# A change to a kernel

A Trainium2 kernel in raw Bass. Each change is traced through the code before it is run; then its result is given, and at the end why.

## The inputs

From the reference program:

~~~python
D_MODEL = 1024
BATCH = 1
SEQ = 256
DEPTH = 2
CHUNK = 64
Q_BLOCK = 128
P_DIM = 256
MLA_HEADS = 8
MLA_NOPE = 64
MLA_ROPE = 32
MLA_V = 64
Q_LORA = 256
KV_LORA = 256
ROPE_BASE = 10000.0
SB_HEADS = 8
SB_DIM = 64
FOX_HEADS = 16
FOX_DIM = 64
D_FF = ((-(-8 * D_MODEL // 3)) + 255) // 256 * 256
DEEPNORM_ALPHA = (2.0 * DEPTH) ** 0.25
DEEPNORM_BETA = (8.0 * DEPTH) ** -0.25
N_EVEN = (DEPTH + 1) // 2
N_ODD = DEPTH // 2
IN_A = Q_LORA + KV_LORA + MLA_ROPE
IN_B = 3 * SB_HEADS * SB_DIM
IN_C = 3 * FOX_HEADS * FOX_DIM + FOX_HEADS
MIX_A = MLA_HEADS * MLA_V + SB_HEADS * SB_DIM
MIX_C = FOX_HEADS * FOX_DIM
DEPTH_2 = 1
D_MIX = D_MODEL
RET_HEADS = 4
RET_DK = 128
RET_DV = 128
RET_CHUNK = 128
NSA_HEADS = 8
NSA_KV_GROUPS = 2
NSA_HPG = NSA_HEADS // NSA_KV_GROUPS
NSA_DH = 64
CMP_LEN = 32
CMP_STRIDE = 16
CMP_HID = 256
SEL_BLOCK = 64
SEL_TOPN = 16
WINDOW = 512
FORCED_SCORE = 1e9
ROPE_THETA = 10000.0
PEER_HEADS = 8
PEER_NKEYS = 128
PEER_TOPK = 16
PEER_DQ = 256
def setup_inputs(seed=0):
    out = dict(first_inputs(seed))
    for name, value in second_inputs(seed + 1).items():
        if name != "x":
            out[name + "_2"] = value
    return out
def setup_inputs(seed=0):
    import zlib
    import numpy as np
    out = dict(_drawn_inputs(seed))
    spreads = {}
    factors = {'a_q_norm': 8.0,
     'a_kv_norm': 8.0,
     'ple_b_gate': 8.0,
     'b_ada_2': 3.448,
     'g_norm_mix_2': 8.0,
     'pe_cmp_k_2': 8.0,
     'pe_cmp_v_2': 8.0,
     'w_cmp_k1_2': 3.569,
     'b_cmp_k1_2': 8.0,
     'w_cmp_k2_2': 3.546,
     'b_cmp_v1_2': 40.966,
     'g_norm_ffn_2': 7.647,
     'g_norm_final_2': 7.789}
    for name, (base, spread) in spreads.items():
        noise = np.random.default_rng([zlib.crc32(name.encode()), seed]).standard_normal(out[name].shape)
        drawn = base * np.exp(spread * noise) if base else spread * noise
        out[name] = __import__('jax').numpy.asarray(drawn.astype(out[name].dtype))
    for name, factor in factors.items():
        out[name] = (out[name] * factor).astype(out[name].dtype)
    return out
~~~

## The kernel

This version passes the check below. Parts that the changes do not touch are left out, as marked.

~~~python
from contextlib import ExitStack
import numpy as np
import concourse.bass as bass
from concourse import mybir
F32 = mybir.dt.float32
F32R = mybir.dt.float32r
U32 = mybir.dt.uint32
ALU = mybir.AluOpType
ACT = mybir.ActivationFunctionType
AX = mybir.AxisListType
ENG = mybir.EngineType
P = 128
S = 256
NT = S // P
D = 1024
KD = D // P
HALF = 512
# ... lines 18 to 20 left out
NH = 8
DH = 64
FOXH = 16
# ... lines 24 to 27 left out
NCB = (S - 32) // 16 + 1
CMPH = 256
NE = 128
PH = 8
TOPK = 16
FIRST = 36
TB = 4
# ... lines 35 to 37 left out
AHEAD = 3
BODY = 2 * RING
PIECE = 1024
# ... lines 41 to 60 left out
class Lane:
    def __init__(self, nc, engine, name):
        self.e, self.sem, self.n, self.seen = engine, nc.alloc_semaphore(f"{name}_done"), 0, {}
    def did(self, instruction):
        instruction.then_inc(self.sem, 1)
        self.n += 1
        return (self.sem, self.n)
    def wait(self, *results):
        for r in results:
            if r is None:
                continue
            sem, value = r
            if self.seen.get(id(sem), 0) < value:
                self.e.wait_ge(sem, value)
                self.seen[id(sem)] = value
def build(nc, a, out):
# ... lines 77 to 79 left out
    T, C, V, G = pe.e, act.e, dve.e, pool.e
    lanes = (pe, act, dve, pool)
    base = ExitStack()
# ... lines 83 to 87 left out
    def sb(stack, name, shape, dt=F32):
        return stack.enter_context(nc.sbuf_tensor(name, shape, dt))
    def load(engine, dst, src, name):
        sem = nc.alloc_semaphore(f"ld_{name}")
        engine.dma_start(dst, src).then_inc(sem, 16)
        return (sem, 16)
    bank = [base.enter_context(nc.psum_tensor(f"bank{i}", [P, HALF], F32))[:, :] for i in range(8)]
# ... lines 95 to 97 left out
    xh = sb(base, "xh", [P, KD, S], F32R)
    xl = sb(base, "xl", [P, KD, S], F32R)
    ring = [sb(base, f"ring{i}", [P, PIECE]) for i in range(RING)]
    wh = [sb(base, f"wh{i}", [P, PIECE], F32R) for i in range(AHEAD)]
    wl = [sb(base, f"wl{i}", [P, PIECE], F32R) for i in range(AHEAD)]
    mod = sb(base, "mod", [P, 6 * KD])
    gains = sb(base, "gains", [P, 2 * KD])
    nhalf = sb(base, "nhalf", [P, 4])
# ... lines 106 to 108 left out
    def vcol(name, k=0, n=1):
        return vec[:, VEC[name][0] + k:VEC[name][0] + k + n]
# ... lines 111 to 114 left out
    s_low = nc.alloc_semaphore("piece_low")
    s_used = nc.alloc_semaphore("piece_used")
    def load_piece(slot, q):
        src = stream[bass.ds(q, 1)].rearrange("a p n -> (a p) n")
# ... lines 119 to 121 left out
    with sp.Fori(1, pieces // RING) as i:
        for u in range(RING):
            sp.wait_ge(s_low, RING * i + (u - RING + 1))
            load_piece(u, RING * i + u)
    for q in range(pieces - pieces % RING, pieces):
        sp.wait_ge(s_low, q - RING + 1)
# ... lines 128 to 131 left out
    def split_high(q, i=None):
        s, rounds = (0, 0) if i is None else (i * BODY, i * (BODY // RING))
        slot = q % RING
        C.wait_ge(landed[slot], rounds * 16 + 16 * (q // RING + 1))
        if q >= AHEAD:
            C.wait_ge(s_used, s + (q - AHEAD + 1))
        C.activation(wh[q % AHEAD][:, :], ring[slot][:, :], ACT.Copy).then_inc(s_high, 1)
    def split_low(q, i=None, low=V):
        s = 0 if i is None else i * BODY
        slot = q % RING
        low.wait_ge(s_high, s + (q + 1))
        low.tensor_tensor(wl[q % AHEAD][:, :], ring[slot][:, :], wh[q % AHEAD][:, :],
                          ALU.subtract).then_inc(s_low, 1)
    def split(q, i=None, low=V):
        split_high(q, i)
        split_low(q, i, low)
    def piece_ops(q, s, products):
# ... lines 149 to 162 stand in the diff
        return range(held["from"], pos["q"])
    def issued():
# ... lines 165 to 170 left out
    def mm3(o, left, right, start, stop):
        T.matmul(o, left[0], right[0], start=start, stop=False, skip_group_check=True)
        T.matmul(o, left[0], right[1], start=False, stop=False, skip_group_check=True)
        return T.matmul(o, left[1], right[0], start=False, stop=stop, skip_group_check=True)
    operand = {"ready": []}
    def need_x(k):
# ... lines 177 to 183 stand in the diff
                need(k)
            for a_, b_ in ((0, 0), (0, 1), (1, 0), (1, 1)):
                t, kk = (a_, b_) if by_token else (b_, a_)
                k, ts, cs = ks[kk], slice(t * P, (t + 1) * P), slice(kk * HALF, (kk + 1) * HALF)
                last = mm3(dst[t], (left[0][:, k, ts], left[1][:, k, ts]), (h[:, cs], l[:, cs]), k == 0, k == nk - 1)
# ... lines 189 to 195 stand in the diff
        if width == HALF:
            for j in range(nk // 2):
                done = two_k(dst, j, nk, left, need_x if left[0] is xh else need, hold and 2 * j + 2 == nk,
                             by_token and 2 * j + 2 == nk)
            return done
        def products(h, l):
            for k in range(nk):
                for t in range(NT):
                    ts = slice(t * P, (t + 1) * P)
                    last = mm3(dst[t], (left[0][:, k, ts], left[1][:, k, ts]),
                               (h[:, k * width:(k + 1) * width], l[:, k * width:(k + 1) * width]), k == 0, k == nk - 1)
            return last
        return step(products)
    def feature_piece(dst, low=V):
        def products(h, l):
            for k in range(KD):
                need_x(k)
                last = mm3(dst, (h[:, k * P:(k + 1) * P], l[:, k * P:(k + 1) * P]),
                           (xh[:, k, :], xl[:, k, :]), k == 0, k == KD - 1)
            return last
        return step(products, low)
    ada = {"next": None, "turn": 0, "every": 2}
    def ada_step():
        ada["turn"] += 1
        if ada["every"] and ada["turn"] % ada["every"] == 0:
            ada_now()
    def ada_now():
# ... lines 223 to 225 left out
        if n < 6 * KD:
            act.wait(ada["done"][n - 2] if n >= 2 else None)
# ... lines 228 to 232 left out
            ada["done"].append(dve.did(V.tensor_tensor_reduce(
                out=t[:, :], in0=t[:, :], in1=ada["silu_c"][:, :], scale=1.0, scalar=0.0,
                op0=ALU.mult, op1=ALU.add, accum_out=mod[:, m:m + 1])))
# ... lines 236 to 264 left out
                operand["ready"].append(dve.did(V.tensor_tensor(xl[:, 2 * i:2 * i + 2, :], src, xh[:, 2 * i:2 * i + 2, :],
                                                                ALU.subtract)))
# ... lines 267 to 276 left out
    def name(s):
        uid[0] += 1
        return f"{s}_{uid[0]}"
    def residual_half(z, st, g, t, y, src):
        V.wait_ge(*y)
        gs = slice(g * HALF, (g + 1) * HALF)
# ... lines 283 to 285 left out
    def token_scale(st, t, stats_done):
# ... lines 287 to 290 left out
        G.wait_ge(*e)
        return pool.did(G.tensor_tensor(ln_rstd[:, t:t + 1], ln_var[:, t:t + 1], nhalf[:, 0:1], ALU.pow))
    def layer_norm(z, st, first, y, src, turn_banks, g, b, lows, meanwhile=None):
# ... lines 294 to 297 left out
        s1 = residual_half(z, st, 1, 1, y, src[1])
# ... lines 299 to 303 left out
        V.wait_ge(*r1)
        n1 = []
# ... lines 306 to 313 stand in the diff
        V.wait_ge(*m)
        return dve.did(V.tensor_tensor(x[:, t, gs], x[:, t, gs], rows[:, r + 1, gs], ALU.add))
    def rope(dst, src, cos, sin, h, d, scope_tiles, ready, free=None):
# ... lines 317 to 319 left out
        s1 = sin[:, 0:hd].unsqueeze(1).broadcast_to([P, h, hd])
# ... lines 321 to 323 left out
        dve.wait(*ready, free)
# ... lines 325 to 336 left out
    def values_T(o, w, v, first=True, last=True):
# ... lines 338 to 341 left out
    def deliver(j, b, done):
        src = b[:, :].rearrange("p (a t) -> p a t", a=2)
        act.wait(done)
        hi = act.did(C.activation(xh[:, 2 * j:2 * j + 2, :], src, ACT.Copy))
        dve.wait(hi)
        operand["ready"][j] = dve.did(V.tensor_tensor(xl[:, 2 * j:2 * j + 2, :], src, xh[:, 2 * j:2 * j + 2, :],
                                                      ALU.subtract))
    def softmax_stream(units, mask, scale, scores, turns, outs, taken, give, masked, fill, opened=None, closing=None):
        n = name("ss")
        scope = ExitStack()
# ... lines 352 to 358 left out
        for st in range(len(units) + 3):
# ... lines 360 to 420 left out
    def pair_turn(dst, src, ready, banks, scale=1.0):
        done = {}
# ... lines 423 to 444 left out
    ada["sem"] = [nc.alloc_semaphore(f"ada_landed{i}") for i in range(2)]
    ada["silu_c"] = sb(layers, "silu_c", [P, D])
    ada["done"] = []
    xt_f = sb(layers, "x_feature_major", [P, KD, S])
# ... lines 449 to 458 left out
        hi = act.did(C.activation(xh[:, js, :], xt_f[:, js, :], ACT.Copy))
        dve.wait(hi)
        operand["ready"].append(dve.did(V.tensor_tensor(xl[:, js, :], xt_f[:, js, :], xh[:, js, :], ALU.subtract)))
# ... lines 462 to 470 left out
    later = {}
    def mixer_a():
        scope = ExitStack()
        sbv = sb(scope, "sb_v", [P, NT, HALF])
        va = sb(scope, "va", [P, NT, HALF])
        qT = sb(scope, "qa_T", [P, NH, S])
        kT = sb(scope, "ka_T", [P, NH, S])
# ... lines 478 to 482 left out
        heads_scope, scope = scope, ExitStack()
# ... lines 484 to 486 left out
        ss = sb(scope, "c_ss", [P, 2 * NT])
        sv = sb(scope, "c_sv", [P, 2 * NT])
# ... lines 489 to 549 left out
        hi = act.did(C.activation(ch[:, :, :], cT, ACT.Copy))
# ... lines 551 to 620 left out
        mixed, masked, scored, spz, cum, left, weighed, valued = {}, {}, {}, {}, {}, {}, {}, {}
        zb = [bank[5], bank[6]]
        def give(j, b, done):
            deliver(j, b, done)
            return operand["ready"][j]
# ... lines 626 to 652 left out
        def fill(st):
            ada_step()
            if st < NH:
                pe.wait(left.get(st - 2))
# ... lines 657 to 672 left out
    def mixer_c(st, norm):
        scope = ExitStack()
        qT = sb(scope, "foxq_T", [P, FOXH, S])
        kT = sb(scope, "foxk_T", [P, FOXH, S])
        vv = sb(scope, "fox_v", [P, NT, D])
        fz = sb(scope, "fox_f", [FOXH, S])
        fa = sb(scope, "fox_a", [FOXH, S])
        fe = sb(scope, "fox_e", [FOXH, S])
# ... lines 681 to 697 stand in the diff
        cu = dve.did(V.tensor_tensor_scan(fcum[:, :], fone[:, :], fz[:, :], 0.0, ALU.mult, ALU.add))
        V.wait_ge(*cu)
# ... lines 700 to 763 stand in the diff
                out_piece(1, st - 16)
        units = [(h, qT[0:DH + 1, h, :], kT[0:DH + 1, h, :], [vv[:, s, h * DH:(h + 1) * DH] for s in range(2)],
# ... lines 766 to 779 left out
    def ffn(st, scope, layer):
        hh = sb(scope, f"h_high{layer}", [P, KF, S], F32R)
        hl = sb(scope, f"h_low{layer}", [P, KF, S], F32R)
        sg = [sb(scope, f"silu{layer}_{i}", [P, S]) for i in range(3)]
        hf = [sb(scope, f"h_full{layer}_{i}", [P, S]) for i in range(3)]
# ... lines 785 to 790 stand in the diff
            q = q0 + 2 * u
            ga, gb = bank[u % 3], bank[3 + u % 3]
            for piece, g in ((0, ga), (1, gb)):
                if piece == 0:
                    if i is not None or u >= 3:
                        T.wait_ge(s_gate, 3 * n3 + 3 * (u - 3) + 1 if i is not None else 3 * (u - 3) + 1)
                def products(h, l, g=g):
                    for k in range(KD):
                        if i is None:
                            need_x(k)
# ... lines 801 to 807 stand in the diff
                    if i is not None or u >= 3:
                        C.wait_ge(s_gate, 3 * n3 + 3 * (u - 3) + 1)
                    C.activation(sg[u % 3][:, :], ga[:, 0:S], ACT.Silu).then_inc(s_silu, 1)
            V.wait_ge(s_used, s + (q + 2))
# ... lines 812 to 819 left out
            V.tensor_tensor(lrow, hf[u % 3][:, :], hrow, ALU.subtract).then_inc(s_gate, 1)
# ... lines 821 to 825 left out
        for u in range(9):
            tile(u, None)
            if u < 4:
                xd = x_block(u % 2, u // 2, 0)
# ... lines 830 to 834 left out
            else:
# ... lines 836 to 841 stand in the diff
        for u in range(3 * (KF // 3), KF):
# ... lines 843 to 851 left out
        if layer == 1:
            while ada["next"] <= 6 * KD:
                ada_now()
            V.wait_ge(*ada["done"][-1])
# ... lines 856 to 858 left out
            V.scalar_tensor_tensor(gains[:, KD:2 * KD], mod[:, 4 * KD:5 * KD], 1.0, vcol("g_ffn", 0, KD), ALU.add, ALU.mult)
        y = project((hh, hl), KF, sums[2:4], need=gated_in, hold=True, by_token=True)
        return first_token["done"], y, sums, (phh, pll, p_ready)
    GATES, PROJS = ([bank[3], bank[5]], [bank[6], bank[7]]), ([bank[0], bank[2]], [bank[1], bank[4]])
    LAST = [bank[0], bank[2], bank[6], bank[7]]
    def ple_product(g, p_in):
        phh, pll, p_ready = p_in
        pe.wait(p_ready)
        return two_k(PROJS[g], 0, 2, (phh, pll), no_need, hold=True, by_token=g == 1)
    def ple(scope, layer, p_in, product0, ss):
        u = sb(scope, f"ple_u{layer}", [P, NT, D])
        sig, done, ready = {}, {}, []
        def gate_sum(g, t, y):
            gs = slice(g * HALF, (g + 1) * HALF)
            V.wait_ge(*y)
# ... lines 874 to 884 stand in the diff
            gs = slice(g * HALF, (g + 1) * HALF)
            C.wait_ge(*done[t, g])
            return act.did(C.activation(z[:, t, gs], x[:, t, gs], ACT.Square, accum_out=ss[:, t, g:g + 1]))
        def turn_half(g):
            out = []
            for t in range(NT):
                T.wait_ge(*done[max(t, 1 - g), g])
                for k in range(4):
                    last = T.transpose(LAST[2 * g + k // 2][:, (k % 2) * S + t * P:(k % 2) * S + (t + 1) * P],
                                       x[:, t, (4 * g + k) * P:(4 * g + k + 1) * P], ident)
                    if t == 1 and k % 2:
                        out.append(pe.did(last))
            return out
        def split_half(g, turned):
            his = []
            for j in range(2):
                src = LAST[2 * g + j][:, :].rearrange("p (a t) -> p a t", a=2)
                js = slice(4 * g + 2 * j, 4 * g + 2 * j + 2)
                C.wait_ge(*turned[j])
                his.append(act.did(C.activation(xh[:, js, :], src, ACT.Copy)))
            for j in range(2):
                src = LAST[2 * g + j][:, :].rearrange("p (a t) -> p a t", a=2)
# ... lines 907 to 934 stand in the diff
            split_high(held["from"] + 1 + AHEAD)
            split_half(1, turn_half(1))
            operand["ready"] = ready
            for q in held_pieces():
# ... lines 939 to 961 stand in the diff
            mixer_a()
# ... lines 963 to 971 left out
        scope = ExitStack()
        st = sb(scope, f"stats{layer}", [P, NT, 2, 6])
        first, y, sums, p_in = ffn(st, scope, layer)
        product = {}
        def meanwhile():
            product["ple"] = ple_product(0, p_in)
        if layer == 1:
            dve.wait(later["rows23"], later["rows4"])
# ... lines 980 to 1005 stand in the diff
        V.wait_ge(*r[1])
        n1 = []
        for gs in (slice(0, HALF), slice(HALF, D)):
# ... lines 1009 to 1013 left out
    def diagonals(dg, col):
        for k in range(KD):
            d_ = dve.did(V.tensor_scalar(dg[:, k, :], ident, mod[:, col + k:col + k + 1], None, ALU.mult))
        return d_
    def row_of(row, dg, ready):
        T.wait_ge(*ready)
# ... lines 1020 to 1022 left out
        b = pe.did(last)
        act.wait(b)
# ... lines 1025 to 1031 stand in the diff
    scope = ExitStack()
# ... lines 1033 to 1039 stand in the diff
    rot = [sb(inner, f"rotated{i}", [P, NT, QC]) for i in range(4)]
    rv = sb(inner, "rv", [P, NT, HALF])
    rg = sb(inner, "rg", [P, NT, HALF])
    rmix = sb(inner, "ret_mix", [P, NT, HALF])
# ... lines 1044 to 1051 left out
    kT = {n: sb(inner, f"kT_{n}", [P, 2, S]) for n in kdup}
    att = [sb(inner, f"ret_w{h}", [P, 384]) for h in range(RH)]
    mh = sb(inner, "mix2_h", [P, KD, S], F32R)
    ml = sb(inner, "mix2_l", [P, KD, S], F32R)
# ... lines 1056 to 1078 left out
    G.memset(kc_pair[:, :, :, :], 0.0)
    G.memset(pc_[:, :, :, :], 0.0)
# ... lines 1081 to 1087 stand in the diff
                need(k)
            for n_ in range(8):
                t, kk = (n_ // 4, n_ % 4) if by_token else (n_ % 2, n_ // 2)
                k, ts, cs = k0 + kk, slice(t * P, (t + 1) * P), slice(kk * QC, (kk + 1) * QC)
                dst = b[t][:, 0:QC] if two_banks else b[:, t * QC:(t + 1) * QC]
                last = mm3(dst, (left[0][:, k, ts], left[1][:, k, ts]), (h[:, cs], l[:, cs]),
                           k == 0 and (t == 0 or two_banks), k == KD - 1)
# ... lines 1095 to 1101 stand in the diff
    def by_token(b):
        return b[:, :].rearrange("p (t c) -> p t c", t=NT)
    def rope_quarter(n, b, h, d, kind, y):
        hd = d // 2
        src = by_token(b)[:, :, 0:h * d].rearrange("p t (h d) -> p t h d", h=h)
# ... lines 1107 to 1110 left out
        dve.wait(added.get("last"))
# ... lines 1112 to 1115 left out
        G.wait_ge(*read[n])
        return ta, tb
    def rotated_quarter(n, b, h, d, kind, y, r, free=None):
        rope_quarter(n, b, h, d, kind, y)
        pool.wait(free)
        added[n] = added["last"] = pool.did(G.tensor_tensor(rot[r][:, :, :].rearrange("p t c -> p (t c)"), rtab[0][:, :],
                                                            rtab[1][:, :], ALU.add))
    def turn_quarter(n, r, b, dst, free):
        pe.wait(added[n], free)
        for kk in range(2):
# ... lines 1126 to 1130 left out
    def turn_key(n, b, ready, free):
        pe.wait(ready, free)
# ... lines 1133 to 1166 left out
    ga1, ga1_done = row_of(ga1_row, row_diag, dg1)
# ... lines 1168 to 1199 left out
        last = T.transpose(bank[5][:, S + t * 32:S + t * 32 + 3 * NH], gt_f[:, t * P:(t + 1) * P], ident[0:3 * NH, 0:3 * NH])
# ... lines 1201 to 1207 left out
    split_mix, masked, cmp_in, copied, decayed = {}, {}, {}, {}, {}
    def give(j, b, done):
        src = b[:, :].rearrange("p (a t) -> p a t", a=2)
        C.wait_ge(*done)
        hi = act.did(C.activation(mh[:, 2 * j:2 * j + 2, :], src, ACT.Copy))
        V.wait_ge(*hi)
        split_mix[j] = dve.did(V.tensor_tensor(ml[:, 2 * j:2 * j + 2, :], src, mh[:, 2 * j:2 * j + 2, :], ALU.subtract))
        return split_mix[j]
# ... lines 1216 to 1218 left out
        def products(h, l):
            for kk in range(4):
                k = 4 * i + kk
                cs = slice(kk * CMPH, (kk + 1) * CMPH)
                last = mm3(b[0:2 * NCB, 0:CMPH], (whole[n][:, k, :, :].rearrange("p g c -> p (g c)"),
                                                   whole_l[n][:, k, :, :].rearrange("p g c -> p (g c)")),
                           (h[:, cs], l[:, cs]), k == 0, k == 15)
            return last
# ... lines 1227 to 1266 left out
        for odd in range(2):
# ... lines 1268 to 1277 left out
        s_ = pe.did(last)
# ... lines 1279 to 1285 left out
        d_ = dve.did(V.tensor_reduce(cmx[:, :, :], sc_[:, :, :, :], AX.X, ALU.max))
# ... lines 1287 to 1299 left out
        d_ = dve.did(V.tensor_reduce(csm[:, :, :], pc_[:, :, :, :], AX.X, ALU.add))
# ... lines 1301 to 1344 left out
    def ret_stats():
# ... lines 1346 to 1350 left out
        V.wait_ge(*d_)
# ... lines 1352 to 1354 left out
        V.wait_ge(*d_)
        e = dve.did(V.tensor_scalar(rvr[:, :], rmv[:, :, :, 1].rearrange("p t h -> p (t h)"), 1e-6, None, ALU.add))
        G.wait_ge(*e)
        copied["rstd"] = pool.did(G.tensor_tensor(rrs[:, :], rvr[:, :], nh8[:, :], ALU.pow))
    def ret_norm():
        V.wait_ge(*copied["rstd"])
# ... lines 1361 to 1366 left out
    def ret_gate(c):
        gs = slice(c * QC, (c + 1) * QC)
        V.wait_ge(*copied[f"rg{c}"])
        V.wait_ge(*copied["norm", c])
        copied["gated", c] = dve.did(V.tensor_tensor(rmix[:, :, gs], rmix[:, :, gs], rg[:, :, gs], ALU.mult))
    def ret_turn(c):
        b = bank[5 + c]
        T.wait_ge(*copied["gated", c])
        for kk in range(2):
# ... lines 1376 to 1379 left out
    def copied_out(n, dst, c, kind, b, y):
        C.wait_ge(*y)
# ... lines 1382 to 1390 stand in the diff
            turn_quarter("rq0", 2, bank[6], rqT[:, 0:2, :], read["rq0"])
        elif st == 1:
# ... lines 1393 to 1453 left out
        elif st == 13:
            copied_out("rg0", rg, 0, ACT.Silu, bank[7], product["rg0"])
            ret_stats()
            pe.wait(copied["rg0"])
# ... lines 1458 to 1480 left out
    dve.wait(gd)
    stream_scope = softmax_stream(units, cst("causal"), DH ** -0.5, bank[0:2], bank[2:4], [bank[4]], {},
# ... lines 1483 to 1514 stand in the diff
    peer = ExitStack()
    WA = sb(peer, "weighted", [P, NE, S])
# ... lines 1517 to 1540 left out
    moved, scored, copied = {}, {}, {}
    for st in range(2 * PH + 1):
# ... lines 1543 to 1561 left out
        copied[ph] = act.did(C.activation(sc1[ph % 2], b2[:, 0:S].rearrange("p (t n) -> p t n", t=NT), ACT.Copy))
# ... lines 1563 to 1575 left out
    q0 = pos["q"]
    pe.wait(*copied.values())
    def down(q, s, u, n, first=False):
        if not first:
            T.wait_ge(s_gelu, n + (u - 2))
        def products(h, l):
            for k in range(KD):
                last = mm3(bank[4 + u % 3][:, 0:S], (h[:, k * P:(k + 1) * P], l[:, k * P:(k + 1) * P]),
                           (xh[:, k, :], xl[:, k, :]), k == 0, k == KD - 1)
            return last
# ... lines 1586 to 1600 left out
    TV = carve(NT, PH, TOPK)
# ... lines 1602 to 1627 left out
        s1 = dve.did(V.tensor_tensor(Wt[:, t, :, :], TV[:, t, :, :], TV[:, t, :, 0:1].broadcast_to([P, PH, TOPK]),
                                     ALU.subtract))
# ... lines 1630 to 1663 left out
    scope = ExitStack()
# ... lines 1665 to 1704 left out
        hi = FIRST + g + 1
        dst = WA[:, 0:hi, TB * g:TB * g + TB]
# ... lines 1707 to 1762 left out
    def weigh(q, s, u, n, first=False):
# ... lines 1764 to 1779 left out
        def products(h, l):
            for t in range(NT):
                ts = slice(t * P, (t + 1) * P)
                for g in range(2):
                    gs = slice(g * HALF, (g + 1) * HALF)
                    last = mm3(bank[2 * g + t][:, :], (wah[u % 3][:, ts], wal[u % 3][:, ts]), (h[:, gs], l[:, gs]),
                               plain and u == 0, plain and u == NE - 1)
            return last
# ... lines 1788 to 1793 left out
        weigh(q, s, u, n, first=i is None and u < 3)
# ... lines 1795 to 1841 left out
    ss, sv, rr = WA[:, 8, 0:NT], WA[:, 9, 0:NT], WA[:, 10, 0:NT]
# ... lines 1843 to 1876 left out
        both = lambda v: v.reshape(NT, P, d).transpose(1, 0, 2).reshape(P, NT * d)
# ... lines 1878 to 1898 left out
def two_tiles(w):
    k, n = w.shape
    return w.reshape(k // 256, 2, P, n // HALF, HALF).transpose(3, 0, 2, 1, 4).reshape(-1, P, PIECE)
def four_tiles(w):
    return w.reshape(-1, 4, P, 256).transpose(0, 2, 1, 3).reshape(-1, P, PIECE)
def quarters(w):
    return np.concatenate([four_tiles(w[:, c:c + 256]) for c in range(0, w.shape[1], 256)])
def eight_tiles(w):
    w = np.pad(w, ((0, 0), (0, -w.shape[1] % P)))
    return w.reshape(KD, P, -1, P).transpose(2, 1, 0, 3).reshape(-1, P, PIECE)
def between(a, b):
    return np.stack([a, b], 1).reshape(-1, P, PIECE)
# ... lines 1911 to 1919 stand in the diff
    uq = g["a_w_uq"][0].reshape(256, NH, QKD)
# ... lines 1921 to 1979 left out
~~~

## The check

Each version is built for the chip and then run in the instruction-level simulator with its race detector on. The run must end, and the outputs must be finite and agree with the reference within bounds. A version can fail by a data race, a semaphore race, a deadlock, NaN or inf, wrong values, a read of memory that it has not written, or a refusal by the build. The simulator fills memory that was never written with NaN and refuses most reads of bytes that still belong to an earlier tile.

## Change 1, to the kernel above

~~~diff
--- before.py
+++ after.py
@@ -149,14 +149,18 @@
         T.wait_ge(s_low, s + (q + 1))
         products(wh[q % AHEAD], wl[q % AHEAD]).then_inc(s_used, 1)
     held = {"from": None}
-    def step(products, low=V, hold=False):
+    def step(products, low=V, hold=False, meantime=None):
         q = pos["q"]
         piece_ops(q, 0, products)
         pos["q"] = q + 1
         if hold and held["from"] is None:
             held["from"] = q
         if held["from"] is None:
-            split(q + AHEAD, low=low)
+            split_high(q + AHEAD)
+        if meantime:
+            meantime((s_used, q + 1))
+        if held["from"] is None:
+            split_low(q + AHEAD, low=low)
             ada_step()
         return (s_used, q + 1)
     def held_pieces():
@@ -177,7 +181,7 @@
         if operand["ready"]:
             pe.wait(operand["ready"][k // 2])
     first_token = {}
-    def two_k(dst, j, nk, left, need, hold=False, by_token=False):
+    def two_k(dst, j, nk, left, need, hold=False, by_token=False, meantime=None):
         def products(h, l):
             ks = (2 * j, 2 * j + 1)
             for k in ks:
@@ -189,7 +193,7 @@
                 if by_token and t == 0 and kk == 1:
                     first_token["done"] = pe.did(last)
             return last
-        return step(products, hold=hold)
+        return step(products, hold=hold, meantime=meantime)
     def no_need(k):
         pass
     def project(left, nk, dst, width=HALF, need=no_need, hold=False, by_token=False):
@@ -306,8 +310,28 @@
         for gs in (slice(0, HALF), slice(HALF, D)):
             n1.append(dve.did(V.tensor_scalar(z[:, 1, gs], z[:, 1, gs], ln_mv[:, 1, 0:1], ln_rstd[:, 1:2],
                                               ALU.subtract, ALU.mult)))
+        if -1 in lows:
+            split_low(held["from"] + AHEAD)
+            split_high(held["from"] + 1 + AHEAD)
         turned = turn_halves(z, turn_banks, (n0, n0), n1)
         split_banks(turn_banks, turned, lambda k: vcol(g, k), lambda k: vcol(b, k), xt_f, lows)
+    rms = {"sv0": sb(base, "rms_sv0", [P, NT]), "sv": sb(base, "rms_sv", [P, NT]), "rr": sb(base, "rms_rr", [P, NT])}
+    def rms_begin(ss, n, squared):
+        sv0, src = rms["sv0"], ss[:, :, 0]
+        V.wait_ge(*squared)
+        if n > 1:
+            m = dve.did(V.tensor_reduce(sv0[:, :], ss[:, :, 0:n], AX.X, ALU.add))
+            V.wait_ge(*m)
+            src = sv0[:, :]
+        rms["first"] = dve.did(V.tensor_scalar(sv0[:, :], src, 1.0 / D, 1e-6, ALU.mult, ALU.add))
+        rms["powers"] = {}
+    def rms_token(ss, n, t, squared):
+        V.wait_ge(*rms["first"])
+        V.wait_ge(*squared)
+        e = dve.did(V.scalar_tensor_tensor(rms["sv"][:, t:t + 1], ss[:, t, n:n + 1], 1.0 / D, rms["sv0"][:, t:t + 1],
+                                           ALU.mult, ALU.add))
+        G.wait_ge(*e)
+        rms["powers"][t] = pool.did(G.tensor_tensor(rms["rr"][:, t:t + 1], rms["sv"][:, t:t + 1], nhalf[:, 0:1], ALU.pow))
     def x_block(t, g, r):
         gs = slice(g * HALF, (g + 1) * HALF)
         m = dve.did(V.tensor_tensor(x[:, t, gs], z[:, t, gs], rows[:, r, gs], ALU.mult))
@@ -681,17 +705,63 @@
         fone = sb(scope, "fox_one", [FOXH, S])
         fcum = sb(scope, "fox_cum", [FOXH, S])
         qone = pool.did(G.memset(qT[DH:DH + 1, :, :], 1.0))
+        copied = {}
+        mh = sb(scope, "fox_mix_h", [P, KD, S], F32R)
+        ml = sb(scope, "fox_mix_l", [P, KD, S], F32R)
+        mixed, masked, split_mix, emptied = {}, {}, {}, {}
+        QV = 256
+        def give(j, b, done):
+            src = b[:, :].rearrange("p (a t) -> p a t", a=2)
+            C.wait_ge(*done)
+            hi = act.did(C.activation(mh[:, 2 * j:2 * j + 2, :], src, ACT.Copy))
+            V.wait_ge(*hi)
+            return dve.did(V.tensor_tensor(ml[:, 2 * j:2 * j + 2, :], src, mh[:, 2 * j:2 * j + 2, :], ALU.subtract))
+        def v_piece(c, half, b):
+            def products(h, l):
+                for kk in range(4):
+                    k = 4 * half + kk
+                    need_x(k)
+                    for t in range(NT):
+                        ts = slice(t * P, (t + 1) * P)
+                        last = mm3(bank[b][:, t * QV:(t + 1) * QV], (xh[:, k, ts], xl[:, k, ts]),
+                                   (h[:, kk * QV:(kk + 1) * QV], l[:, kk * QV:(kk + 1) * QV]), k == 0 and t == 0, k == KD - 1)
+                return last
+            if half == 0:
+                pe.wait(emptied.get(b))
+            y = step(products)
+            if half == 1:
+                C.wait_ge(*y)
+                emptied[b] = act.did(C.activation(vv[:, :, c * QV:(c + 1) * QV],
+                                                  bank[b][:, :].rearrange("p (t c) -> p t c", t=NT), ACT.Copy))
+        def head_piece(kind, m, b):
+            dst = qT if kind == "q" else kT
+            pe.wait(emptied.get(b))
+            y = feature_piece(bank[b][:, 0:S])
+            C.wait_ge(*y)
+            for odd in range(2):
+                emptied[b] = copied[kind, 2 * m + odd] = act.did(
+                    C.activation(dst[0:DH, 2 * m + odd, :], bank[b][odd * DH:(odd + 1) * DH, 0:S], ACT.Copy))
+        def out_piece(g, j):
+            b = bank[6:8] if g == 0 else bank[0:2]
+            if j == 0 and g == 0:
+                pe.wait(emptied[6], emptied[7])
+            if j == 0 and g == 1:
+                pe.wait(masked[FOXH - 2], masked[FOXH - 1])
+            last = g == 1 and j == KD // 2 - 1
+            mixed[g] = two_k(b, j, KD, (mh, ml), lambda k: pe.wait(split_mix[k // 2]), hold=j == KD // 2 - 1, by_token=last)
+        V.memset(fone[:, :], 1.0)
+        v_piece(0, 0, 6)
         f = feature_piece(bank[5][:, 0:S])
-        V.memset(fone[:, :], 1.0)
         V.wait_ge(*f)
         zf = dve.did(V.tensor_scalar(fz[:, :], bank[5][0:FOXH, 0:S], vcol("b_f")[0:FOXH, :], None, ALU.add))
-        V.wait_ge(*zf)
         C.wait_ge(*zf)
         ab = act.did(C.activation(fa[:, :], fz[:, :], ACT.Abs))
         C.wait_ge(*ab)
         ex = act.did(C.activation(fe[:, :], fa[:, :], ACT.Exp, scale=-1.0))
+        v_piece(0, 1, 6)
         C.wait_ge(*ex)
         ln = act.did(C.activation(fe[:, :], fe[:, :], ACT.Ln, bias=1.0))
+        head_piece("q", 0, 7)
         V.wait_ge(*ln)
         lf = dve.did(V.scalar_tensor_tensor(fz[:, :], fz[:, :], 0.0, fe[:, :], ALU.min, ALU.subtract))
         V.wait_ge(*lf)
@@ -700,64 +770,43 @@
         cum = dve.did(V.tensor_scalar(fcum[:, :], fcum[:, :], -float(DH ** 0.5), None, ALU.mult))
         G.wait_ge(*cum)
         ld_cum = load(G, kT[DH:DH + 1, :, :], fcum[:, :], "fox_cum")
-        copied = {}
-        mh = sb(scope, "fox_mix_h", [P, KD, S], F32R)
-        ml = sb(scope, "fox_mix_l", [P, KD, S], F32R)
-        mixed, masked, split_mix = {}, {}, {}
-        def give(j, b, done):
-            src = b[:, :].rearrange("p (a t) -> p a t", a=2)
-            C.wait_ge(*done)
-            hi = act.did(C.activation(mh[:, 2 * j:2 * j + 2, :], src, ACT.Copy))
-            V.wait_ge(*hi)
-            return dve.did(V.tensor_tensor(ml[:, 2 * j:2 * j + 2, :], src, mh[:, 2 * j:2 * j + 2, :], ALU.subtract))
-        def v_piece(g, j):
-            b = bank[6:8]
-            if j == 0:
-                pe.wait(copied.get("k"), copied.get("q"))
-            y = two_k(b, j, KD, (xh, xl), need_x)
-            if j == KD // 2 - 1:
-                C.wait_ge(*y)
-                for t in range(NT):
-                    copied["v", g] = act.did(C.activation(vv[:, t, g * HALF:(g + 1) * HALF], b[t][:, :], ACT.Copy))
-        def head_piece(kind, m):
-            b, dst = (bank[6], qT) if kind == "q" else (bank[7], kT)
-            pe.wait(copied.get(kind), copied.get(("v", 0)), copied.get(("v", 1)))
-            y = feature_piece(b[:, 0:S])
-            C.wait_ge(*y)
-            for odd in range(2):
-                copied[kind] = copied[kind, 2 * m + odd] = act.did(
-                    C.activation(dst[0:DH, 2 * m + odd, :], b[odd * DH:(odd + 1) * DH, 0:S], ACT.Copy))
-        def out_piece(g, j):
-            b = bank[6:8] if g == 0 else bank[0:2]
-            if j == 0 and g == 0:
-                pe.wait(copied["q"], copied["k"])
-            if j == 0 and g == 1:
-                pe.wait(masked[FOXH - 2], masked[FOXH - 1])
-            last = g == 1 and j == KD // 2 - 1
-            mixed[g] = two_k(b, j, KD, (mh, ml), lambda k: pe.wait(split_mix[k // 2]), hold=last, by_token=last)
-        for j in range(KD // 2):
-            v_piece(0, j)
-        for m in range(2):
-            head_piece("q", m)
-            head_piece("k", m)
+        head_piece("k", 0, 6)
         def fill(st):
             if st % 2 and st < 17:
-                ada_step()
+                ada_now()
             if st == 0:
-                head_piece("q", 2)
-                head_piece("k", 2)
-            elif st < 3:
-                head_piece("qk"[st - 1], 3)
-            elif st < 7:
-                v_piece(1, st - 3)
-                if st == 6:
-                    head_piece("q", 4)
-            elif st < 13:
-                if st == 7:
-                    head_piece("k", 4)
-                    head_piece("q", 5)
-                else:
-                    head_piece("kq"[st % 2], (st + 3) // 2)
+                head_piece("q", 1, 7)
+                head_piece("k", 1, 6)
+            elif st == 1:
+                head_piece("q", 2, 7)
+            elif st == 2:
+                head_piece("k", 2, 6)
+                v_piece(1, 0, 7)
+            elif st == 3:
+                v_piece(1, 1, 7)
+            elif st == 4:
+                head_piece("q", 3, 6)
+                head_piece("k", 3, 7)
+            elif st == 5:
+                head_piece("q", 4, 6)
+            elif st == 6:
+                head_piece("k", 4, 7)
+                v_piece(2, 0, 6)
+            elif st == 7:
+                v_piece(2, 1, 6)
+            elif st == 8:
+                head_piece("q", 5, 7)
+                head_piece("k", 5, 6)
+            elif st == 9:
+                head_piece("q", 6, 7)
+            elif st == 10:
+                head_piece("k", 6, 6)
+                v_piece(3, 0, 7)
+            elif st == 11:
+                v_piece(3, 1, 7)
+            elif st == 12:
+                head_piece("q", 7, 6)
+                head_piece("k", 7, 7)
             elif st < 16:
                 out_piece(0, st - 13)
             else:
@@ -785,6 +834,16 @@
         s_silu = nc.alloc_semaphore(f"silu_done{layer}")
         s_gate = nc.alloc_semaphore(f"gate_steps{layer}")
         q0 = pos["q"]
+        def products_side_by_side():
+            T.wait_ge(s_low, q0 + 2)
+            for k in range(KD):
+                need_x(k)
+                for piece in range(2):
+                    h, l = wh[(q0 + piece) % AHEAD], wl[(q0 + piece) % AHEAD]
+                    last = mm3(bank[3 * piece][:, 0:S], (h[:, k * P:(k + 1) * P], l[:, k * P:(k + 1) * P]),
+                               (xh[:, k, :], xl[:, k, :]), k == 0, k == KD - 1)
+                    if k == KD - 1:
+                        last.then_inc(s_used, 1)
         def tile(u, i):
             n3 = 0 if i is None else i * 3
             s = 0 if i is None else i * BODY
@@ -801,7 +860,10 @@
                         last = mm3(g[:, 0:S], (h[:, k * P:(k + 1) * P], l[:, k * P:(k + 1) * P]),
                                    (xh[:, k, :], xl[:, k, :]), k == 0, k == KD - 1)
                     return last
-                piece_ops(q + piece, s, products)
+                if u or i is not None:
+                    piece_ops(q + piece, s, products)
+                elif piece == 0:
+                    products_side_by_side()
                 split(q + piece + AHEAD, i)
                 if piece == 0:
                     C.wait_ge(s_used, s + (q + 1))
@@ -836,6 +898,9 @@
                 ada_now()
         if layer == 0:
             later["rows01"] = load_rows(0, 2, xd)
+        else:
+            later["rows23"] = load_rows(2, 4, (s_used, q0 + 20))
+            later["rows4"] = load_rows(4, 5, (s_used, q0 + 32))
         with nc.Fori(3, KF // 3, engines=(ENG.PE, ENG.Activation, ENG.DVE)) as i:
             for u in range(3):
                 tile(u, i)
@@ -874,11 +939,13 @@
             b = dve.did(V.tensor_tensor(u[:, t, gs], GATES[g][t][:, :], rows[:, 4, gs], ALU.add))
             C.wait_ge(*b)
             sig[t, g] = act.did(C.activation(u[:, t, gs], u[:, t, gs], ACT.Sigmoid))
-        def gated(g, t, y):
+        def gated(g, t, y, between=None):
             gs = slice(g * HALF, (g + 1) * HALF)
             V.wait_ge(*sig[t, g])
             V.wait_ge(*y)
             m = dve.did(V.tensor_tensor(u[:, t, gs], u[:, t, gs], PROJS[g][t][:, :], ALU.mult))
+            if between:
+                between()
             V.wait_ge(*m)
             done[t, g] = dve.did(V.tensor_tensor(x[:, t, gs], x[:, t, gs], u[:, t, gs], ALU.add))
         def square(g, t):
@@ -907,28 +974,30 @@
                 js = slice(4 * g + 2 * j, 4 * g + 2 * j + 2)
                 V.wait_ge(*his[j])
                 ready.append(dve.did(V.tensor_tensor(xl[:, js, :], src, xh[:, js, :], ALU.subtract)))
-        for j in range(4):
-            y = two_k(GATES[0], j, KD, (xh, xl), need_x)
-            xd = x_block(j % 2, j // 2, 2)
+        def first_sums(y):
+            x_block(1, 1, 2)
+            for t in range(NT):
+                gate_sum(0, t, y)
+        def first_gated(y):
+            for t in range(NT):
+                gated(0, t, product0)
+        for j in range(3):
+            two_k(GATES[0], j, KD, (xh, xl), need_x, meantime=lambda y, j=j: x_block(j % 2, j // 2, 2))
+        two_k(GATES[0], 3, KD, (xh, xl), need_x, meantime=first_sums)
+        two_k(GATES[1], 0, KD, (xh, xl), need_x, meantime=first_gated)
+        two_k(GATES[1], 1, KD, (xh, xl), need_x)
+        if layer == 1:
+            square(0, 0)
+        two_k(GATES[1], 2, KD, (xh, xl), need_x)
         if layer == 0:
-            later["rows23"] = load_rows(2, 4, xd)
-        for t in range(NT):
-            gate_sum(0, t, y)
-        for j in range(4):
-            y = two_k(GATES[1], j, KD, (xh, xl), need_x, hold=j == 3, by_token=j == 3)
-            if j == 0:
-                for t in range(NT):
-                    gated(0, t, product0)
-                if layer == 1:
-                    for t in range(NT):
-                        s_ = square(0, t)
-            if j == 2 and layer == 0:
-                split_half(0, turn_half(0))
+            split_half(0, turn_half(0))
+        else:
+            s_ = square(0, 1)
+        y = two_k(GATES[1], 3, KD, (xh, xl), need_x, hold=True, by_token=True)
         gate_sum(1, 0, first_token["done"])
         y1 = ple_product(1, p_in)
         gate_sum(1, 1, y)
         if layer == 0:
-            later["rows4"] = load_rows(4, 5, sig[1, 1])
             split_high(held["from"] + AHEAD)
             gated(1, 0, first_token["done"])
             gated(1, 1, y1)
@@ -939,23 +1008,22 @@
                 split_low(q + AHEAD)
             held_over()
         else:
+            rms_begin(ss, 1, s_)
             gated(1, 0, first_token["done"])
             s0 = square(1, 0)
-            gated(1, 1, y1)
-            s1 = square(1, 1)
-            return s_, (s0, s1)
+            gated(1, 1, y1, lambda: rms_token(ss, 1, 0, s0))
+            rms_token(ss, 1, 1, square(1, 1))
     def load_rows(lo, hi, read):
         G.wait_ge(*read)
         return load(G, rows[:, lo:hi, :], a["rows1"][lo:hi].unsqueeze(0).broadcast_to([P, hi - lo, D]), f"rows1_{lo}")
     ada["next"] = None
     for layer in range(2):
-        if layer == 1:
-            ada["every"] = 2
+        ada["every"] = 0
         scope = ExitStack()
         st = sb(scope, f"stats_mix{layer}", [P, NT, 2, 6])
         def norm1(first, y, src, layer=layer, st=st):
             dve.wait(later["rows" if layer == 0 else "rows01"])
-            layer_norm(z, st, first, y, src, bank[4:8], f"ln1_g{layer}", f"ln1_b{layer}", (3,))
+            layer_norm(z, st, first, y, src, bank[4:8], f"ln1_g{layer}", f"ln1_b{layer}", (3,) if layer == 0 else (-1, 3))
         if layer == 1:
             mixer_c(st, norm1)
         else:
@@ -980,26 +1048,12 @@
         layer_norm(z, st, first, y, sums[2:4], sums, f"ln2_g{layer}", f"ln2_b{layer}", (0, 1), meanwhile)
         ada["every"] = 0
         ss = sb(scope, f"rms_ss{layer}", [P, NT, 4])
-        squared = ple(scope, layer, p_in, product["ple"], ss)
+        ple(scope, layer, p_in, product["ple"], ss)
         if layer == 0:
             release()
             scope.close()
-    def rms_operand(scope, which, ss, n, squared, src, banks, dst, tmp):
-        sv0 = sb(scope, name("rms_sv0"), [P, NT])
-        sv = sb(scope, name("rms_sv"), [P, NT])
-        rr = sb(scope, name("rms_rr"), [P, NT])
-        V.wait_ge(*squared[0])
-        if n > 1:
-            m = dve.did(V.tensor_reduce(sv0[:, :], ss[:, :, 0:n], AX.X, ALU.add))
-            V.wait_ge(*m)
-        m = dve.did(V.tensor_scalar(sv0[:, :], ss[:, :, 0] if n == 1 else sv0[:, :], 1.0 / D, 1e-6, ALU.mult, ALU.add))
-        V.wait_ge(*m)
-        r = []
-        for t in range(NT):
-            V.wait_ge(*squared[1][t])
-            e = dve.did(V.scalar_tensor_tensor(sv[:, t:t + 1], ss[:, t, n:n + 1], 1.0 / D, sv0[:, t:t + 1], ALU.mult, ALU.add))
-            G.wait_ge(*e)
-            r.append(pool.did(G.tensor_tensor(rr[:, t:t + 1], sv[:, t:t + 1], nhalf[:, 0:1], ALU.pow)))
+    def rms_operand(which, src, banks, dst, tmp):
+        rr, r = rms["rr"], rms["powers"]
         C.wait_ge(*r[0])
         n0 = act.did(C.activation(dst[:, 0, :], src[:, 0, :], ACT.Copy, scale=rr[:, 0:1]))
         split_high(held["from"] + AHEAD)
@@ -1025,7 +1079,7 @@
         for g in range(2):
             c = act.did(C.activation(row[:, g * HALF:(g + 1) * HALF], bank[6 + g][:, :], ACT.Copy))
         return row, c
-    rms_operand(scope, 0, ss, 1, squared, x, LAST, z, xt_f)
+    rms_operand(0, x, LAST, z, xt_f)
     release()
     scope.close()
     layers.close()
@@ -1033,7 +1087,6 @@
     ga1_row = sb(scope, "ga1", [P, D])
     row_diag = sb(scope, "row_diag", [P, KD, P])
     ss2 = sb(scope, "rms_ss2", [P, NT, 4])
-    squares = {}
     inner = ExitStack()
     QC = 256
     rtab = [sb(inner, f"rope_n{i}", [P, HALF]) for i in range(2)]
@@ -1081,7 +1134,7 @@
     z1 = pool.did(G.memset(vblk[:, :, :, :], 0.0))
     V.memset(nh8[:, :], -0.5)
     read, added, turned_in = {}, {}, {}
-    def quarter(b, left, k0, need, by_token=False):
+    def quarter(b, left, k0, need, by_token=False, meantime=None):
         two_banks = isinstance(b, tuple)
         def products(h, l):
             for k in range(k0, k0 + 4):
@@ -1095,7 +1148,7 @@
                 if by_token and t == 0 and kk == 3:
                     first_token["done"] = pe.did(last)
             return last
-        return step(products, hold=by_token)
+        return step(products, hold=by_token, meantime=meantime)
     def both(b):
         quarter(b, (xh, xl), 0, need_x)
         return quarter(b, (xh, xl), 4, need_x)
@@ -1382,9 +1435,9 @@
         copied[n] = act.did(C.activation(dst[:, :, c * QC:(c + 1) * QC], by_token(b), kind))
     product = {}
     outs_of = [bank[7], bank[5], bank[6], (bank[0], bank[1])]
-    def out_piece(g, half, free=None, by_token=False):
+    def out_piece(g, half, free=None, by_token=False, meantime=None):
         pe.wait(free)
-        return quarter(outs_of[g], (mh, ml), 4 * half, lambda k: pe.wait(split_mix[k // 2]), by_token)
+        return quarter(outs_of[g], (mh, ml), 4 * half, lambda k: pe.wait(split_mix[k // 2]), by_token, meantime)
     def fill(st):
         if st == 0:
             product["rq1"] = both(bank[7])
@@ -1483,32 +1536,47 @@
                                   lambda g, b, done: give(2 + g, b, done), masked, fill, opened, closing)
     resid = [sb(stream_scope, f"gated_mix{i}", [P, NT, QC]) for i in range(2)]
     pe.wait(masked[14], masked[15])
-    for g in range(4):
-        if g == 3:
-            out_piece(3, 0)
-        y = out_piece(g, 1, by_token=g == 3)
+    summed = {}
+    dve.wait(ga1_done)
+    def residual_quarter(g, y):
         gs = slice(g * QC, (g + 1) * QC)
-        dve.wait(ga1_done)
-        if g < 3:
-            V.wait_ge(*y)
-            d_ = dve.did(V.tensor_tensor(resid[g % 2][:, :, :], by_token(outs_of[g]),
-                                         ga1[:, gs].unsqueeze(1).broadcast_to([P, NT, QC]), ALU.mult))
-            V.wait_ge(*d_)
-            xd = dve.did(V.tensor_tensor(x[:, :, gs], x[:, :, gs], resid[g % 2][:, :, :], ALU.add))
-        for t in range(NT):
-            if g == 3:
-                V.wait_ge(*(y if t else first_token["done"]))
-                d_ = dve.did(V.tensor_tensor(resid[1][:, t, :], outs_of[3][t][:, 0:QC], ga1[:, gs], ALU.mult))
-                V.wait_ge(*d_)
-                xd = dve.did(V.tensor_tensor(x[:, t, gs], x[:, t, gs], resid[1][:, t, :], ALU.add))
-            C.wait_ge(*xd)
-            squares[t, g] = act.did(C.activation(rmix[:, t, 0:QC], x[:, t, gs], ACT.Square, accum_out=ss2[:, t, g:g + 1]))
+        V.wait_ge(*y)
+        m = dve.did(V.tensor_tensor(resid[g % 2][:, :, :], by_token(outs_of[g]),
+                                    ga1[:, gs].unsqueeze(1).broadcast_to([P, NT, QC]), ALU.mult))
+        V.wait_ge(*m)
+        summed[g] = dve.did(V.tensor_tensor(x[:, :, gs], x[:, :, gs], resid[g % 2][:, :, :], ALU.add))
+    def square_quarter(g, t, ready):
+        gs = slice(g * QC, (g + 1) * QC)
+        C.wait_ge(*ready)
+        return act.did(C.activation(rmix[:, t, 0:QC], x[:, t, gs], ACT.Square, accum_out=ss2[:, t, g:g + 1]))
+    for g in range(3):
+        out_piece(g, 1, meantime=lambda y, g=g: residual_quarter(g, y))
+        if g:
+            for t in range(NT):
+                square_quarter(g - 1, t, summed[g - 1])
+    out_piece(3, 0)
+    for t in range(NT):
+        s_ = square_quarter(2, t, summed[2])
+    rms_begin(ss2, 3, s_)
+    y = out_piece(3, 1, by_token=True)
+    gs = slice(3 * QC, D)
+    V.wait_ge(*first_token["done"])
+    m = dve.did(V.tensor_tensor(resid[1][:, 0, :], outs_of[3][0][:, 0:QC], ga1[:, gs], ALU.mult))
+    V.wait_ge(*m)
+    xd = dve.did(V.tensor_tensor(x[:, 0, gs], x[:, 0, gs], resid[1][:, 0, :], ALU.add))
+    s0 = square_quarter(3, 0, xd)
+    V.wait_ge(*y)
+    m = dve.did(V.tensor_tensor(resid[1][:, 1, :], outs_of[3][1][:, 0:QC], ga1[:, gs], ALU.mult))
+    rms_token(ss2, 3, 0, s0)
+    V.wait_ge(*m)
+    xd = dve.did(V.tensor_tensor(x[:, 1, gs], x[:, 1, gs], resid[1][:, 1, :], ALU.add))
+    rms_token(ss2, 3, 1, square_quarter(3, 1, xd))
     release()
     stream_scope.close()
     inner.close()
     xn = sb(scope, "x_normed", [P, NT, D])
     xg = sb(scope, "x_gained", [P, KD, S])
-    rms_operand(scope, 1, ss2, 3, (squares[1, 2], (squares[0, 3], squares[1, 3])), x, bank[4:8], xn, xg)
+    rms_operand(1, x, bank[4:8], xn, xg)
     release()
     scope.close()
     early.close()
@@ -1911,9 +1979,9 @@
 def fox(w, w_out):
     def heads(m):
         return [eight_tiles(w[:, D * i + m * P:D * i + (m + 1) * P]) for i in range(2)]
-    v = [two_tiles(w[:, 2 * D + g * HALF:2 * D + (g + 1) * HALF]) for g in range(2)]
-    return [eight_tiles(w[:, 3 * D:]), v[0], *heads(0), *heads(1), *heads(2), *heads(3), v[1],
-            *heads(4), *heads(5), *heads(6), *heads(7), w_out[[0, 1, 2, 4, 5, 6, 3, 7]]]
+    v = [four_tiles(w[:, 2 * D + c * 256:2 * D + (c + 1) * 256]) for c in range(4)]
+    return [v[0][0:1], eight_tiles(w[:, 3 * D:]), v[0][1:2], *heads(0), *heads(1), heads(2)[0], heads(2)[1], v[1], *heads(3), *heads(4), v[2],
+            *heads(5), *heads(6), v[3], *heads(7), w_out[[0, 1, 2, 4, 5, 6, 3, 7]]]
 def layouts(i):
     g = {k: np.asarray(v) for k, v in i.items()}
     a_in, c_in, w2_in = g["a_w_in"][0], g["c_w_in"][0], g["w_in_2"][0]
~~~

### Trace

1. The diff, hunk by hunk.
 - `step`, `two_k`: new `meantime`, between `split_high` and `split_low`.
 - `layer_norm`: with -1 in `lows`, one low and one high split before the turns. New base tiles `rms_sv0`, `rms_sv`, `rms_rr`.
 - `mixer_c`: values in four 256-column pieces, banks 6 and 7, `emptied` per bank. A value piece now precedes the `f` piece. `out_piece(0, 3)` is held.
 - `ffn`: first two pieces interleaved over banks 0 and 3; `load_rows` for rows 2 to 4 of layer 1.
 - `ple`: sums moved into `meantime`, squares and rms moved; `rms_operand` reduced.
 - `ada["every"] = 0` for both layers; `ada_now` in fill.
 - Second mixer tail: `residual_quarter`, `square_quarter`.
 - `fox`: new stream order.

2. Does the stream order match? The host gives v0 first half, f, v0 second half, q0 k0 q1 k1 q2 k2, v1 (2), q3 k3 q4 k4, v2 (2), q5 k5 q6 k6, v3 (2), q7 k7. The kernel issues v_piece(0,0), f, v_piece(0,1), q0, k0, then fill 0: q1 k1; 1: q2; 2: k2, v1; 3: v1; 4: q3 k3; 5: q4; 6: k4, v2; 7: v2; 8: q5 k5; 9: q6; 10: k6, v3; 11: v3; 12: q7 k7. These are equal. `four_tiles` of [1024,256] gives (2,P,1024), four k tiles of 256 columns, as `h[:, kk * QV:...]` reads. Eight value pieces before, eight now. The outputs run (0,0..2), (1,0..2), then positions 3 and 7.

3. Does a missing `step` wait stall the engines? In `step`, PE issues q, ACT issues `split_high(q+3)` waiting `s_used >= q+1`, and `meantime`, which is handed `(s_used, q+1)` to wait on, runs ahead of DVE's `split_low`. PE already has q+1 and q+2 split. No cycle closes.

4. Value accumulation: `k == 0 and t == 0` starts once in bank 6. The t=1 columns find clear bits and overwrite, since `first_mm` clears the whole bank and quadrants (the Trainium skill, "PSUM — Partial Sum Buffer"). The `f` piece between the halves uses bank 5, so bits in bank 6 survive. v1 sits in bank 7 across fill 2 and 3 with nothing else there; v2 in bank 6 across 6 and 7, v3 in bank 7 across 10 and 11, likewise. Fine.

5. Are values visible to PE? v0 copy is `emptied[6]`, waited by k0 on bank 6. v1 copy is `emptied[7]`, waited by k3 on bank 7 in fill 4. v2 is waited by k5 in fill 8, v3 by k7 in fill 12. Heads 4, 8 and 12 need them around those steps or later. Closed by `pe.wait(emptied.get(b))`.

6. What about the first writes, where `emptied.get(6)` is None? The preceding stage is `ple` of layer 0. There `LAST = [bank[0], bank[2], bank[6], bank[7]]`. `split_half(0)` reads banks 0 and 2 and appends ready[0], ready[1]. `split_half(1, turn_half(1))` reads bank 6 with an ACT Copy into `xh[:, 4:6]` and a DVE subtract into `xl[:, 4:6]`, whose result is ready[2]. Bank 7 gives ready[3].
 `v_piece(0, 0, 6)` runs k = 0..3, and `need_x(k)` waits `operand["ready"][k // 2]`, that is ready[0] and ready[1] only. Its first matmul writes bank 6 with start=True at k=0, after ready[0] alone.

7. Could the piece's own wait order it? Let F be the held piece: GATES[1] j=3 is F and `ple_product(1)` is F+1, so v_piece(0,0) is q = F+2. It waits `s_low >= F+3`. Piece F+2 was split by the step of F-1, before the hold. The held low splits are F+3 and F+4 and come after `split_half(1)` on DVE, so they are not covered. PE queue order puts the bank 6 transposes before this matmul, but says nothing about ACT and DVE reading them. In the old code the first piece was `feature_piece(bank[5])`, which passes `need_x` for k 0..7 and thus ready[2] and ready[3] before bank 6 is touched.

8. Is there another wait? Between the two stand `held_over()`, `release()` and `scope.close()`. The bodies of `held_over` and `release` are left out. A release that made PE wait on DVE would order this; one that only makes the SBUF writers wait would not. PE writes no SBUF, so freeing tiles does not itself require PE to wait. The new order, a piece that needs only x tiles 0..3 ahead of one needing all eight, gains time only if PE is not held there. On the printed lines bank 6 is written while ACT and DVE may be reading it. The same skill page makes this a bank collision as well.

9. q0 on bank 7 comes after `f` has waited for all x tiles, so it is ordered. `f` on bank 5 follows the gate sums that precede the ready results.

10. `products_side_by_side`: `s_low >= q0+2` covers both slots. Bank 3 is now written when x tile 0 is ready; in layer 1 bank 3 served score turns, read before the norm's input existed, and in layer 0 it holds the norm's own input, which DVE reads before it makes ready[0]. `s_used` rises once per piece, in order.

11. Row loads: Pool waits `s_used >= q0+20` and `q0+32`, both reached inside the PE loop, which does not involve Pool. Rows 2 to 4 of layer 0 were read by DVE long before its low splits feeding those pieces. `dve.wait(later["rows23"], later["rows4"])` precedes use.

12. rms: `rms_begin(ss, 1, s_)` follows square(0,1); ACT counts cover square(0,0). `rms_token` waits `rms["first"]` and its square before reading. In the tail, rms_begin with n=3 waits the last of the three quarters' squares. `resid[0]` reuse at g=2 follows the wait on g=1's product, whose count exceeds `summed[0]`. Powers are waited through `r[0]`, `r[1]`.

13. Held pieces of mixer_c are now two, with lows (-1, 3). The explicit `split_low(held["from"] + AHEAD)` and `split_high(held["from"] + 1 + AHEAD)` fit that; the handling in `split_banks` is left out, so nothing is claimed there. Removing `V.wait_ge(*zf)` is harmless: DVE's next use waits `ln`, which follows `zf` through ACT.

14. Weighing: one unordered pair stands on the printed lines, v_piece(0,0)'s write to bank 6 against `split_half(1)`'s reads. It would be met at the start of layer 1, before any value could be compared. Only an unprinted PE wait in `release` would close it. The rest closes. The forecast is a data race in PSUM, with real room for a pass.

Verdict before the run: it fails with a data race (chance of passing: 45 in 100).

### Result

The version failed with a data race.

~~~text
PsumBankConflict: PSUM bank conflict (core 0): Activation READ(bank6) and the earlier PE WRITE(bank6) both use PSUM bank 6, partitions 0-31, and nothing orders them: the earlier instruction is PE instruction #2123 and engine Activation is only synchronized with PE instructions through #2104.
Prior Instruction I-3473 :  PE Matmult out=[dt.float32@bank6_set+256:[[512, 128], [1, 256]]] in=[dt.float32r@wl0_set+512:[[1024, 128], [1, 256]], dt.float32r@xh_set+640:[[2048, 128], [1, 128]]] start_tensor_calc=False stop_tensor_calc=False tile_size=(128, 128) tile_position=(0, 0) 
Current Instruction I-3426 : ACT Activation wait:S[pe_done]>=82 out=[dt.float32r@xh_set+1024:[[2048, 128], [1, 512]]] in=[dt.float32@bank6_set:[[512, 128], [1, 512]], 0, 1, 0] func=ActivationFunctionType.Copy  update:S[act_done]++1
~~~

## Trying a fix

Step 6 found it: `xh_set+640` is k=2, t=1 of `v_piece(0, 0, 6)`, and `xh_set+1024` is the bank 6 Copy in `split_half(1)`. PE needs ready[2], whose DVE subtract follows that Copy, before the first bank 6 write; `need_x(4)` supplies it.

~~~diff
--- before.py
+++ after.py
@@ -751,4 +751,5 @@
             mixed[g] = two_k(b, j, KD, (mh, ml), lambda k: pe.wait(split_mix[k // 2]), hold=j == KD // 2 - 1, by_token=last)
         V.memset(fone[:, :], 1.0)
+        need_x(4)
         v_piece(0, 0, 6)
         f = feature_piece(bank[5][:, 0:S])
~~~

`need_x(4)` makes PE wait for the DVE subtract that reads bank 6; that subtract itself waits for the ACT Copy, so both readers precede the write. The transposes and held pieces it depends on are issued earlier, so no cycle closes. Bank 7 stays covered by `f`. No count or space changes. The risk is a later fault that this one hid, such as the two held pieces with lows (-1, 3) or bank 3 in `products_side_by_side`. Chance of passing: 82 in 100.

The patched version failed with a data race.

~~~text
RaceCondition: Single-core race (core 0)
WRITE(ret_mix) without proper synchronization with prior op WRITE(ret_mix) which is Activation instruction #679, but this WRITE is only synchronized with Activation instructions through #677.
Prior Instruction I-9062 : ACT Activation wait:S[dve_done]>=583 out=[dt.float32@ret_mix_set:[[1024, 128], [1, 256]], dt.float32@rms_ss2_set:[[8, 128], [1, 1]]] in=[dt.float32@x_set:[[2048, 128], [1, 256]], 0, 1, 0] func=ActivationFunctionType.Square  update:S[act_done]++1
Current Instruction I-9100 : ACT Activation wait:S[dve_done]>=585 out=[dt.float32@ret_mix_set:[[1024, 128], [1, 256]], dt.float32@rms_ss2_set+1:[[8, 128], [1, 1]]] in=[dt.float32@x_set+256:[[2048, 128], [1, 256]], 0, 1, 0] func=ActivationFunctionType.Square  update:S[act_done]++1
~~~

### A second try, on top of the first

The first fault is gone; one it hid now shows. Both writes go to `rmix[:, 0, 0:QC]`: the prior is `square_quarter(0, 0, ...)`, Activation #679, the current `square_quarter(1, 0, ...)`, adding into `rms_ss2_set+1`. The latter waits only for `summed[1]`. In `out_piece(1, 1)`, `residual_quarter(1)` now runs between #678, its `split_high`, and its `split_low`. So `summed[1]` follows only the low split of `out_piece(0, 1)`, which waited for high split #677. The old code took x sums after `split_low`, whose wait on the high split issued after the earlier squares ordered them; `meantime`, and issuing the squares of group g - 1 only after `out_piece(g, 1)`, removed that. Group 2 has the same gap; and since `summed[2]` also precedes its own `split_low`, alternating two scratch halves alone would leave group 2 against group 0 open. Each square therefore has to wait for the previous square of its token. Group 3 is ordered already through `rms_begin`.

~~~diff
--- before.py
+++ after.py
@@ -1547,8 +1547,11 @@
         V.wait_ge(*m)
         summed[g] = dve.did(V.tensor_tensor(x[:, :, gs], x[:, :, gs], resid[g % 2][:, :, :], ALU.add))
+    squares = {}
     def square_quarter(g, t, ready):
         gs = slice(g * QC, (g + 1) * QC)
+        act.wait(squares.get(t))
         C.wait_ge(*ready)
-        return act.did(C.activation(rmix[:, t, 0:QC], x[:, t, gs], ACT.Square, accum_out=ss2[:, t, g:g + 1]))
+        squares[t] = act.did(C.activation(rmix[:, t, 0:QC], x[:, t, gs], ACT.Square, accum_out=ss2[:, t, g:g + 1]))
+        return squares[t]
     for g in range(3):
         out_piece(g, 1, meantime=lambda y, g=g: residual_quarter(g, y))
~~~

Each Square on a token's scratch now waits for the completion count of that token's previous Square, so groups 1 and 2 are both ordered. The awaited instruction is earlier on the same engine and depends on nothing later, so no cycle arises. `squares.get(t)` is None for group 0, which `Lane.wait` skips. No bytes or semaphores are added. What remains is a further fault after this point, in the rest of the tail or the second `rms_operand`; the printed waits there close. Chance of passing: 87 in 100.

The patched version passed the check.

The pass confirms both waits together; the second run alone showed that `need_x(4)` removes the bank conflict. The patched version was not run on a chip. Both waits cure their faults by real order. Given up is the start of `v_piece(0, 0, 6)` on `ready[0]` and `ready[1]` alone; the piece keeps its place. For group 3 the new wait repeats an order that `rms_begin` already gives.

## Why change 1 failed

The deciding rule comes from the message and the PSUM page: accesses by different engines to one bank and quadrant must be ordered. Before the change `f` came first, on bank 5, and its `need_x` for k = 0..7 waited `ready[2]` and `ready[3]` before any piece wrote bank 6.

The second rule comes from the second run's message: two Activation writes to the same SBUF bytes need a wait, direct or through another engine, that reaches the completion of the first one, or an explicit drain of Activation between them.

A chip could be harmed by the first fault: where the accesses overlap in time the page gives `PSUM_COLLISION` and wrong reads, and the matmul could also overwrite tiles 4 and 5 before they are copied (not run). For the second, no printed line reads the squares left in `rmix`, so no harm to a value is shown.

The trace in hindsight. The verdict was right, and by the real cause. Steps 6 and 7 decided it: the operand waits of `v_piece(0, 0, 6)` stop at `ready[1]`, and `s_low >= F+3` does not cover the readers of bank 6.

"The rest closes" in step 14 is false: the second run failed on the reuse of `rmix[:, t, 0:QC]`. Step 12 checks the reuse of `resid[0]` and the waits on the squares' sums, but not the scratch that the squares write. The trace named no second fault.

Step 8 left open whether the unprinted `held_over()` or `release()` makes PE wait. The first message settles that for this pair: nothing orders them. Step 10 on bank 3's earlier readers, the "around those steps" of step 5 and the `split_banks` part of step 13 rest on left-out lines. The first failing run did not settle them all; the patched version keeps those parts and passes.

To carry over. When pieces are reordered so that one needing only some operand tiles comes first, check that its waits also cover the last readers of the PSUM bank it writes. An operand wait for all tiles may have been what protected that bank before. Likewise, when work moves ahead of a split's wait, check which reused scratch that wait had ordered, even between two writes of one engine.
